# A change to a kernel

A Trainium2 kernel in raw Bass. Each change is traced through the code before it is run; then its result is given, and at the end why.

## The inputs

From the reference program:

~~~python
D_MODEL = 1024
BATCH = 1
SEQ = 512
DEPTH = 1
DEC_BATCH = 8
DEC_SEQ = 1
PAST_LEN = 1024
PAGE_SIZE = 128
N_META = 16
N_HEADS = 8
HEAD_DIM = 64
ATTN_WIDTH = N_HEADS * HEAD_DIM
N_IDX_HEADS = 8
IDX_DIM = 64
TOPK_MAX = 256
N_BUCKETS = 32
MAX_DISTANCE = 128
POOL_WINDOWS = (2, 4, 8, 16)
POOL_GROUPS = 4
POOL_WIDTH = D_MODEL // 2
POOL_GROUP_DIM = POOL_WIDTH // POOL_GROUPS
POOL_STATE = 15
N_EXPERTS = 32
TOP_EXPERTS = 4
D_EXPERT = D_MODEL
SWIGLU_LIMIT = 7.0
SWIGLU_ALPHA = 1.702
MOE_BLOCK = 64
Q_BLOCK = 128
EPS = 1e-6
SEG_WIDTHS = (ATTN_WIDTH, ATTN_WIDTH, ATTN_WIDTH, N_IDX_HEADS * IDX_DIM, IDX_DIM, N_IDX_HEADS, POOL_WIDTH, D_MODEL, D_MODEL)
IN_WIDTH = sum(SEG_WIDTHS)
kernel_name = 'dsa_pool_moe_hybrid_step'
_drawn_inputs = setup_inputs
def setup_inputs(seed: int = 0) -> dict:
    key = jax.random.key(seed)
    ks = jax.random.split(key, 24)
    f32 = jnp.float32
    n_pages = PAST_LEN // PAGE_SIZE
    n_used = DEC_BATCH * n_pages
    n_pool = n_used + n_used // 4
    def nrm(k, shape, scale):
        return jax.random.normal(k, shape, f32) * scale
    return {
        'x_prompt': nrm(ks[0], (BATCH, SEQ, D_MODEL), 1.0),
        'x_sample': nrm(ks[1], (DEC_BATCH, DEC_SEQ, D_MODEL), 1.0),
        'cache_k': nrm(ks[2], (DEPTH, n_pool, PAGE_SIZE, N_HEADS, HEAD_DIM), 1.0),
        'cache_v': nrm(ks[3], (DEPTH, n_pool, PAGE_SIZE, N_HEADS, HEAD_DIM), 1.0),
        'cache_kidx': nrm(ks[4], (DEPTH, n_pool, PAGE_SIZE, IDX_DIM), 1.0),
        'state_pool': nrm(ks[5], (DEPTH, DEC_BATCH, POOL_STATE, POOL_WIDTH), 1.0),
        'page_table': jax.random.permutation(ks[6], n_pool)[:n_used].reshape(DEC_BATCH, n_pages).astype(jnp.int32),
        'meta_tokens': nrm(ks[7], (N_META, D_MODEL), 1.0),
        'rel_bias': nrm(ks[8], (N_BUCKETS, N_HEADS), 0.5),
        'g_mix': 1.0 + nrm(ks[9], (DEPTH, D_MODEL), 0.05),
        'w_in': nrm(ks[10], (DEPTH, D_MODEL, IN_WIDTH), D_MODEL ** -0.5),
        'w_pool_mix': nrm(ks[11], (DEPTH, POOL_GROUPS, POOL_GROUP_DIM, POOL_GROUP_DIM), POOL_GROUP_DIM ** -0.5),
        'pool_scale': 1.0 + nrm(ks[12], (DEPTH, POOL_WIDTH), 0.05),
        'w_br_attn': nrm(ks[13], (DEPTH, ATTN_WIDTH, D_MODEL), ATTN_WIDTH ** -0.5),
        'w_br_pool': nrm(ks[14], (DEPTH, POOL_WIDTH, D_MODEL), POOL_WIDTH ** -0.5),
        'w_out': nrm(ks[15], (DEPTH, D_MODEL, D_MODEL), D_MODEL ** -0.5),
        'g_ffn': 1.0 + nrm(ks[16], (DEPTH, D_MODEL), 0.05),
        'w_router': nrm(ks[17], (DEPTH, D_MODEL, N_EXPERTS), D_MODEL ** -0.5),
        'b_router': nrm(ks[18], (DEPTH, N_EXPERTS), 0.01),
        'w_gate_up': nrm(ks[19], (DEPTH, N_EXPERTS, D_MODEL, 2 * D_EXPERT), D_MODEL ** -0.5),
        'b_gate_up': nrm(ks[20], (DEPTH, N_EXPERTS, 2 * D_EXPERT), 0.01),
        'w_down': nrm(ks[21], (DEPTH, N_EXPERTS, D_EXPERT, D_MODEL), D_EXPERT ** -0.5),
        'b_down': nrm(ks[22], (DEPTH, N_EXPERTS, D_MODEL), 0.01),
        'g_final': 1.0 + nrm(ks[23], (D_MODEL,), 0.05),
    }
def setup_inputs(seed=0):
    import zlib
    import numpy as np
    out = dict(_drawn_inputs(seed))
    spreads = {}
    factors = {'b_gate_up': 8.0, 'b_down': 8.0}
    for name, (base, spread) in spreads.items():
        noise = np.random.default_rng([zlib.crc32(name.encode()), seed]).standard_normal(out[name].shape)
        drawn = base * np.exp(spread * noise) if base else spread * noise
        out[name] = jnp.asarray(drawn.astype(out[name].dtype))
    for name, factor in factors.items():
        out[name] = (out[name] * factor).astype(out[name].dtype)
    return out
~~~

## The kernel

This version passes the check below. Parts that the changes do not touch are left out, as marked.

~~~python
from contextlib import ExitStack
import concourse.bass as bass
import numpy as np
from concourse import mybir
F32 = mybir.dt.float32
BF16 = mybir.dt.bfloat16
I32 = mybir.dt.int32
U32 = mybir.dt.uint32
ALU = mybir.AluOpType
ACT = mybir.ActivationFunctionType
AX = mybir.AxisListType
POOL = mybir.EngineType.Pool
SP = mybir.EngineType.SP
P = 128
D = 1024
KD = D // P
META, SEQ, NS = 16, 512, 8
NP_ = META + SEQ
NT = NP_ + NS
HALF = NT // 2
NTILE = 5
# ... lines 22 to 31 left out
NE, TOPE = 32, 4
CAP = 96
SLOTS = 128
GRP = 32
PASSES = -(-NT // CAP)
SELS = NE + 1
ROUNDS = 3
SEG = 512
# ... lines 40 to 53 left out
def build_step(nc, xT, xnat, consts, g_mix, w_mt, w_wi, w_v, w_mix, pool_scale, w_bra, w_brp, w_out,
# ... lines 55 to 58 left out
    with ctx:
        def sb(name, shape, dt=F32):
            return ctx.enter_context(nc.sbuf_tensor(name, shape, dt))
        def sem(name):
            return ctx.enter_context(nc.semaphore(name))
        def dram(name, shape, dt=F32):
            return nc.dram_tensor(name, shape, dt).ap()
# ... lines 66 to 72 stand in the diff
        KI = sb("region_ki", [P, NT])
        WR = sb("region_w", [P, 4 * 1024])
        cst = sb("cst", [P, C_W])
        ones = sb("ones", [P, P])
# ... lines 77 to 86 left out
        idx_i = [sb(f"idx_i{n}", [P, 1], I32) for n in range(2)]
        cnt_i = sb("cnt_i", [1, 8], I32)
        pt_sb = sb("pt_sb", [1, NS * NPAGE], I32)
        choices = sb("choices", [P, NTILE * SELS * 3])
# ... lines 91 to 97 stand in the diff
            v = region[:, at:at + n]
            names = "abcd"[:len(shape)]
            if len(shape) == 1:
                return v
            return v.rearrange(f"p ({' '.join(names)}) -> p {' '.join(names)}", **dict(zip(names[1:], shape[1:])))
        def slot(n):
            return n * RING
# ... lines 105 to 108 left out
        tokid = cst[:, C_TOK:C_TOK + NTILE]
        trash = cst[:, C_TRASH:C_TRASH + 1]
# ... lines 111 to 123 left out
        attnT = part(X1, 0, 4, NT)
        kiT = KI[:, :]
        vN = part(VN, 0, NTILE, AW)
        wring = part(WR, 0, 4, 1024)
# ... lines 128 to 135 stand in the diff
        wi_sb = part(W6, slot(2) + 3824, KD, H)
        vexp = part(W6, slot(2) + 2208, 2, AW)
        pt = [part(W6, slot(2) + 512 * n, 512) for n in range(4)]
        causal0 = part(W6, slot(2) + 2048, P)
# ... lines 140 to 158 left out
        wo = [part(W6, slot(n), KD, 512) for n in range(2)]
        def xn(t):
            return part(QK, D * t, D) if t < 4 else part(VN, 0, D)
# ... lines 162 to 169 stand in the diff
        rt_log = part(WR, 2048, NTILE, NE)
        rt_eq = part(WR, 2208, NTILE, TOPE, NE)
        rt_eg = part(WR, 2848, NTILE, TOPE, NE)
        rt_m = part(WR, 3488, NTILE, NE)
        rt_g = part(WR, 3648, NTILE, NE)
        rt_e = part(WR, 3808, NTILE, 8)
# ... lines 176 to 189 stand in the diff
        up_t = [part(XR, 2176 + 4 * SEG * n + SEG, SEG) for n in range(2)]
        sg_t = [part(XR, 2176 + 4 * SEG * n + 2 * SEG, SEG) for n in range(2)]
        act_t = [part(XR, 2176 + 4 * SEG * n + 3 * SEG, SEG) for n in range(2)]
        yf = part(W6, 0, NTILE, D)
# ... lines 194 to 209 left out
        gcol = [small(206 + n) for n in range(2)]
        spare = small(208)
        unused = [small(209 + n) for n in range(2)]
        top_v = part(WR, 3936, NTILE, 8)
        top_i = part(WR, 3976, NTILE, 8).bitcast(U32)
        PS = ctx.enter_context(nc.psum_tensor("PS", [P, 8, 512], F32))
        PSF = PS[:, :, :].rearrange("p a b -> p (a b)")
        def bank(n, w=512, at=0):
            return PSF[:, 512 * n + at:512 * n + at + w]
# ... lines 219 to 221 left out
        PTB = [bank(2), bank(3)]
        L_g = [bank(4, 256), bank(5, 256)]
        L_n = [bank(6, 1)[0:32], bank(7, 1)[0:32]]
# ... lines 225 to 239 stand in the diff
        kv_full = [sem(f"kv_full{n}") for n in range(2)]
        r_full = [sem(f"ring_full{n}") for n in range(6)]
        gath = [sem(f"gathered{n}") for n in range(2)]
# ... lines 243 to 258 left out
        def link(eng, ins, name, count):
            count[0] += 1
            ins.then_inc(S[name], 1)
            eng.wait_ge(S[name], count[0])
        block = ctx.enter_context(nc.Block())
        @block.sync
        def _(sp):
            def item(n):
                if n >= 4:
                    sp.wait_ge(S["proj_done"], job_of(n - 4) + 1)
# ... lines 269 to 276 left out
            def pages(n):
                if n >= 2:
                    sp.wait_ge(S["kvu"], n - 1)
# ... lines 280 to 282 left out
                for j, page in enumerate(found):
                    sp.dma_start(kv[n % 2][:, j, :], cache[bass.ds(page, 1)].rearrange("a p x -> (a p) x")).then_inc(kv_full[n % 2], 16)
# ... lines 285 to 287 left out
            sp.dma_start(gmix_sb, g_mix).then_inc(S["gmix_in"], 16)
            sp.dma_start(pt_sb[:, :], page_table).then_inc(S["small_in"], 16)
            sp.dma_start(psc_sb, pool_scale).then_inc(S["small_in"], 16)
            sp.dma_start(wi_sb, w_wi).then_inc(S["small_in"], 16)
# ... lines 292 to 306 stand in the diff
            sp.dma_start(strip, bias_strip).then_inc(S["strip_in"], 16)
            sp.wait_ge(S["dots_ready"], len(DOTS))
            sp.wait_ge(S["zi_set"], 16 * 16)
            sp.dma_start(o_state, state[:, 1:, :]).then_inc(S["out_done"], 16)
# ... lines 311 to 317 stand in the diff
            sp.wait_ge(S["dots_ready"], len(DOTS) + 1)
            sp.dma_start(bias_sb, bias_s).then_inc(S["bias_in"], 16)
# ... lines 320 to 324 left out
            sp.dma_start(o_kT, kT).then_inc(S["out_done"], 16)
            sp.dma_start(o_kiT, kiT[0:64, :]).then_inc(S["out_done"], 16)
            sp.wait_ge(S["pool_done"], PG)
            sp.dma_start(o_v[0:4 * P].rearrange("(t p) x -> p t x", p=P), vN[:, 0:4, :]).then_inc(S["out_done"], 16)
            sp.dma_start(o_v[4 * P:NT], vN[0:TAIL, 4, :]).then_inc(S["vtail_out"], 16)
            sp.wait_ge(S["vtail_out"], 16)
            for b in range(NS):
                sp.dma_start(vexp[8 * (b % 4):8 * (b % 4) + 8, b // 4, :], o_v[NP_ + b].partition_broadcast(8)).then_inc(S["vnew_in"], 16)
# ... lines 333 to 337 left out
            def ring_load(c, e):
                if c < 4:
                    src = w_gu[bass.ds(e, 1), c].rearrange("a p x -> (a p) x")
                else:
# ... lines 342 to 348 stand in the diff
            sp.wait_ge(S["ao_taken"], NTILE)
            for n in range(N_MT + 4 + 3 * KD, ITEMS):
                item(n)
            for t in range(NTILE):
                sp.dma_start(xn(t)[0:TROWS[t]], xnat[t * P:t * P + TROWS[t]]).then_inc(S["xn_in"], 16)
            for c in range(2, 6):
                ring_load(c, 0)
            sp.wait_ge(S["proj_done"], J_A + KD)
            sp.dma_start(gffn, g_ffn.partition_broadcast(P)).then_inc(S["late_in"], 16)
            sp.dma_start(gfin, g_final.partition_broadcast(P)).then_inc(S["late_in"], 16)
            sp.dma_start(rt_br, b_router.partition_broadcast(P)).then_inc(S["late_in"], 16)
            for t in range(NTILE):
                sp.wait_ge(S["dve_taken"], KD + t + 1)
                sp.dma_start(y_acc[t * P:t * P + TROWS[t]], xn(t)[0:TROWS[t]]).then_inc(S["acc_init"], 16)
                sp.wait_ge(S["hf_done"], t + 1)
                sp.dma_start(h_rows[t * P:t * P + TROWS[t]], hf(t)[0:TROWS[t]]).then_inc(S["acc_init"], 16)
            for c in range(2):
                ring_load(c, 0)
# ... lines 367 to 373 stand in the diff
                    sp.wait_ge(S["round_done"], (b * NE + e - 1) * ROUNDS + 1)
                    ring_load(0, e)
                    sp.wait_ge(S["round_done"], (b * NE + e - 1) * ROUNDS + 2)
# ... lines 377 to 384 stand in the diff
            experts(0, 1)
            sp.wait_ge(S["cnt_ready"], 1)
            most = sp.value_load(cnt_i[0:1, 0:1], min_val=0, max_val=NT)
# ... lines 388 to 393 left out
            for t in range(NTILE):
                sp.wait_ge(S["fin_y"], t + 1)
                sp.dma_start(o_y[t * P:t * P + TROWS[t]], yf[0:TROWS[t], t, :]).then_inc(S["out_done"], 16)
            sp.wait_ge(S["out_done"], 16 * (4 + NTILE))
        @block.gpsimd
        def _(po):
            n = [0]
            po.wait_ge(S["cst_in"], 16)
            po.memset(ones[:, :], 1.0).then_inc(S["ones_set"], 1)
            po.memset(eps_t, EPS).then_inc(S["eps_set"], 1)
            po.wait_ge(S["ones_set"], 1)
# ... lines 405 to 407 left out
            for b in range(NS):
                _, found = nc.values_load_multi_w_load_instructions(pt_sb[0:1, NPAGE * b:NPAGE * b + NPAGE], [POOL], min_val=0, max_val=NPOOL - 1)
                for g, page in enumerate(found):
                    lo = 64 * (b % 2)
                    po.dma_start(kidx[lo:lo + 64, b // 2, g * PAGE:g * PAGE + PAGE], cache_kiT[bass.ds(page, 1)].rearrange("a p x -> (a p) x"))\
                        .then_inc(S["kidx_in"], 16)
# ... lines 414 to 422 left out
                po.tensor_copy(kidx[64 * r:64 * r + 64, :, PAST], kiT[64 * r:64 * r + 64, NP_ + r:NT:2]).then_inc(S["kinew_set"], 1)
# ... lines 424 to 429 left out
            po.tensor_scalar(wblk[0:64], wsel, wcol[0:64], None, ALU.mult).then_inc(S["wblk_done"], 1)
# ... lines 431 to 443 left out
            for g in range(PG):
# ... lines 445 to 454 left out
                link(po, po.tensor_tensor(sd, pT[:, g, PAD + NP_:PAD + NT], st[:, :, 14], ALU.add), "po_step", n)
                for k in range(2, w):
                    link(po, po.tensor_tensor(sd, sd, st[:, :, 15 - k], ALU.add), "po_step", n)
                link(po, po.tensor_tensor(src[:, PAD:2 * PAD], src[:, PAD:2 * PAD], rcnt[:, g, :], ALU.mult), "po_step", n)
                link(po, po.tensor_scalar(src[:, 2 * PAD:], src[:, 2 * PAD:], 1.0 / w, None, ALU.mult), "po_step", n)
                po.dma_start(o_pT[:, g, :], pT[:, g, PAD + NP_ - 15:PAD + NT]).then_inc(S["ztmp_in"], 16)
                po.wait_ge(S["ztmp_in"], 16 * (g + 1))
                po.tensor_tensor(pT[:, g, PAD:], src[:, PAD:], pT[:, g, PAD:], ALU.subtract).then_inc(S["pool_done"], 1)
                po.wait_ge(S["pool_done"], g + 1)
# ... lines 464 to 468 left out
            po.wait_ge(S["qz_done"], 1)
            po.memset(qT[0:64], 0.0).then_inc(S["qz_zero"], 1)
            po.wait_ge(S["qz_zero"], 1)
            for d in range(KD):
                po.wait_ge(S["act_taken"], J_GATE + 3 * d + 2)
                po.tensor_tensor(sbb[:, d, :], sbb[:, d, :], btmp, ALU.mult).then_inc(S["b_mult"], 1)
                po.wait_ge(S["b_mult"], d + 1)
# ... lines 476 to 480 left out
            for i, (t, h) in enumerate(HEADS):
                if i == 1:
                    po.wait_ge(S["attn_s_done"], 2)
                if h == 0 and t:
                    po.wait_ge(S["mask_done"], t)
                if i >= 2:
                    po.wait_ge(S["lgp_done"], i - 1)
                r, w = ROWS[t], KEYS[t]
                m = causal0 if t == 0 else score[:, SCORE_AT[t]:SCORE_AT[t] + w]
                po.tensor_tensor(mb[i % 2][0:r, 0:w], m[0:r], strip[0:r, h, 512 - P * t:512 - P * t + w], ALU.add)\
                    .then_inc(S["mb_done"], 1)
                po.wait_ge(S["mb_done"], i + 1)
            po.wait_ge(S["m_done"], KD)
            link(po, po.memset(zrow[0:CAP], 0.0), "po_step", n)
            for a in range(2):
                po.dma_start(y_acc[NT:NT + CAP, 512 * a:512 * a + 512], zrow[0:CAP]).then_inc(scat[a], 16)
                po.wait_ge(scat[a], 16)
# ... lines 498 to 510 stand in the diff
                with po.Fori(0, NE // 2) as i:
                    for u in range(2):
# ... lines 513 to 519 left out
                        po.sem_inc(S["pool_may"], 1)
                        po.indirect_dma_start(y_acc, bass.IndirectOffsetOnAxis(ap=idx_i[u][0:CAP, :], axis=0),
                                              ysc[u][0:CAP], None, compute_op=ALU.add).then_inc(scat[u], 16)
# ... lines 523 to 532 left out
        def _(act):
            def take(j, dst, src, func=ACT.Copy, scale=1.0):
                act.wait_ge(S["proj_done"], j + 1)
# ... lines 536 to 545 left out
            act.wait_ge(S["proj_done"], 1)
# ... lines 547 to 654 left out
            def experts(b):
                hTe_out(b * SELS + 1)
                with act.Fori(0, NE // 2) as i:
                    for u in range(2):
                        e = i * 2 + u
                        ne = b * NE + e
# ... lines 661 to 690 left out
        def _(pe):
# ... lines 692 to 913 left out
            def hf_turn(t):
                r = TROWS[t]
                if t:
                    pe.wait_ge(S["hfT_taken"], t)
                pe.wait_ge(S["hf_done"], t + 1)
                for k in range(KD):
                    mm = pe.transpose(PSF[:, 3072 + r * k:3072 + r * k + r], hf(t)[0:r, P * k:P * k + P], ident[0:r, 0:r])
                mm.then_inc(S["hfT_ready"], 1)
            def route(t):
                r = TROWS[t]
                pe.wait_ge(S["hfT_taken"], t + 1)
                if t >= 2:
                    pe.wait_ge(S["log_taken"], t - 1)
                for k in range(KD):
                    mm = pe.matmul(bank(4 + t % 2, NE)[0:r], hfT[t % 2][:, k, 0:r], wr_sb[:, k, :], start=(k == 0), stop=(k == KD - 1))
                mm.then_inc(S["router_ready"], 1)
            for t in range(NTILE):
# ... lines 931 to 935 left out
                mm.then_inc(S["proj_done"], 1)
# ... lines 937 to 943 left out
            pe.wait_ge(S["m_ready"], 1)
            pe.matmul(bank(6, NE * NTILE), tri, rt_m.rearrange("p t e -> p (t e)"), start=True, stop=False)
            pe.matmul(bank(6, NE * NTILE), ones[:, :], rt_before[:, 0:NTILE, :].rearrange("p t e -> p (t e)"), start=False, stop=True)
            pe.matmul(bank(6, NE, NE * NTILE), ones[:, :], rt_before[:, NTILE, :], start=True, stop=True).then_inc(S["rank_ready"], 1)
            pe.wait_ge(S["gtr_ready"], 1)
            for t in range(4):
                pe.transpose(bank(7, P, P * t)[0:NE], rt_g[:, t, :], ident)
            pe.wait_ge(S["log_taken"], NTILE)
            pe.transpose(bank(5, P)[0:NE], rt_g[:, 4, :], ident).then_inc(S["gtr_ready"], 1)
# ... lines 953 to 959 stand in the diff
                pe.wait_ge(gath[u], half * 16)
                for k in range(KD):
                    mm = pe.transpose(bank(5 + k // 4, CAP, CAP * (k % 4)), xg[u][0:CAP, P * k:P * k + P], ident[0:CAP, 0:CAP])
                mm.then_inc(S["xt_ready"], 1)
            def weights(c):
# ... lines 965 to 975 stand in the diff
                    for j, (q, g) in enumerate(((0, 0), (0, 1), (0, 2), (1, 2))):
                        pe.matmul(bank(3)[GRP * j:GRP * j + GRP], actT[:, k, GRP * g:GRP * g + GRP], w_dn[:, k, 512 * q:512 * q + 512],
                                  start=(k == 0), stop=(k == KD - 1))
            def down_rest(ks):
                for k in ks:
                    for j, (q, g) in enumerate(((2, 0), (2, 1), (3, 0), (3, 1))):
                        mm = pe.matmul(bank(4, 256)[GRP * j:GRP * j + GRP], actT[:, k, GRP * g:GRP * g + GRP], w_dn[:, k, 256 * q:256 * q + 256],
                                       start=(k == 0), stop=(k == KD - 1))
                mm.then_inc(S["down_done"], 1)
            def experts(b):
# ... lines 986 to 999 stand in the diff
                        pe.wait_ge(r_full[2], (ne + 1) * 16)
                        pe.wait_ge(r_full[3], (ne + 1) * 16)
                        gu_round(bank(1), ((2, 0), (2, 1), (2, 2), (3, 2)))
                        gu_round(bank(2), ((1, 0), (1, 1), (3, 0), (3, 1)))
                        pe.wait_ge(S["act_full"], ne * 2 + 1)
# ... lines 1005 to 1011 left out
                        pe.wait_ge(S["actT_ready"], ne * 2 + 1)
                        pe.wait_ge(S["y_ready"], ne + 1)
                        pe.wait_ge(r_full[4], (ne + 1) * 16)
                        down_wide(range(4))
                        pe.wait_ge(S["act_full"], ne * 2 + 2)
# ... lines 1017 to 1020 left out
                        pe.wait_ge(S["actT_ready"], ne * 2 + 2)
                        pe.wait_ge(r_full[5], (ne + 1) * 16)
# ... lines 1023 to 1031 left out
            pe.wait_ge(S["bd_in"], 16)
            pe.wait_ge(S["gT_done"], 1)
            for t in range(NTILE):
# ... lines 1035 to 1038 left out
                mm.then_inc(S["gb_ready"], 1)
        @block.vector
        def _(dve):
            n = [0]
            L = lambda ins: link(dve, ins, "dve_step", n)
            dve.memset(pT[:, :, 0:PAD], 0.0)
            dve.memset(pool_a[:, 0:PAD], 0.0)
# ... lines 1046 to 1057 stand in the diff
            for k in range(KD):
                dve.scalar_tensor_tensor(out=hT[:, k, :], in0=x_in[:, k, :], scalar=gmix_sb[:, k:k + 1], in1=KI[:, :],
                                         op0=ALU.mult, op1=ALU.mult).then_inc(S["h_done"], 1)
            dve.wait_ge(S["act_taken"], J_WI + 1)
            for i, (t, h) in enumerate(DOTS):
                dve.wait_ge(S["relu_done"], i + 1)
# ... lines 1064 to 1066 left out
                if h == 0:
                    dve.tensor_scalar(sc, rl, wi_nat[0:r, t, h:h + 1], None, ALU.mult).then_inc(S["acc_done"], 1)
                else:
                    dve.wait_ge(S["acc_done"], i)
                    dve.scalar_tensor_tensor(out=sc, in0=rl, scalar=wi_nat[0:r, t, h:h + 1], in1=sc,
                                             op0=ALU.mult, op1=ALU.add).then_inc(S["acc_done"], 1)
            dve.wait_ge(S["dots_ready"], len(DOTS) + 2)
            dve.tensor_copy(score_s[0:NS], PSF[0:NS, 4 * 512:4 * 512 + KEYS_S]).then_inc(S["sidx_taken"], 1)
            dve.wait_ge(S["sidx_taken"], 1)
# ... lines 1076 to 1080 left out
            dve.tensor_scalar(score_s[0:NS], score_s[0:NS], (NONCAUSAL + TAKEN) / 2, OUT, ALU.is_gt, ALU.mult).then_inc(S["smask_done"], 1)
            dve.wait_ge(S["Lqk_done"], 1)
            dve.wait_ge(S["slot5_set"], 1)
            dve.wait_ge(S["bias_in"], 16)
# ... lines 1085 to 1088 left out
            dve.tensor_reduce(mx2, lg_s, AX.X, ALU.max).then_inc(S["lgs_done"], 1)
            dve.wait_ge(S["mxT_ready"], 1)
            L(dve.tensor_reduce(mq, bank(7, P)[0:2].rearrange("g (j x) -> g x j", j=4), AX.X, ALU.max))
            dve.tensor_scalar(mq4.rearrange("g (j x) -> g j x", j=4), mq.unsqueeze(1).broadcast_to([2, 4, 32]), -1.0, None, ALU.mult)\
                .then_inc(S["mq_done"], 1)
            dve.wait_ge(S["mb_ready"], 1)
            dve.tensor_copy(nmx2, bank(7, 2, P)).then_inc(S["nmax_s"], 1)
# ... lines 1096 to 1100 left out
                dve.tensor_scalar(sc, sc, (NONCAUSAL + TAKEN) / 2, OUT, ALU.is_gt, ALU.mult).then_inc(S["mask_done"], 1)
# ... lines 1102 to 1105 left out
                dve.tensor_scalar(lg_s[:, g, :], lg_s[:, g, :], rs2[:, g:g + 1], None, ALU.mult).then_inc(S["ps_norm"], 1)
# ... lines 1107 to 1130 left out
                dve.tensor_scalar(p, p, rsum[0:ROWS[t], i:i + 1], None, ALU.mult).then_inc(S["p_norm"], 1)
            for i, (t, h) in enumerate(HEADS):
# ... lines 1133 to 1135 left out
                if i >= 4:
                    dve.wait_ge(S["pt_ready"], i - 3)
                dve.tensor_tensor_reduce(lg[i % 4][0:r, 0:w], SB_[i % 2][0:r, 0:w], mb[i % 2][0:r, 0:w], -1.0, 3.0e38,
                                         ALU.add, ALU.min, nmax[0:r, i:i + 1]).then_inc(S["lgp_done"], 1)
# ... lines 1140 to 1142 left out
            dve.wait_ge(S["b_mult"], KD)
            for d in range(KD):
                j = J_A + d
                dve.wait_ge(S["proj_done"], j + 1)
                m = sga[:, d, :].rearrange("p (a b) -> p a b", a=2)
                dve.tensor_tensor(m, PB[j % 2][:, :, 0:HALF], m, ALU.mult).then_inc(S["dve_taken"], 1)
                dve.wait_ge(S["dve_taken"], d + 1)
                dve.tensor_tensor(sga[:, d, :], sga[:, d, :], sbb[:, d, :], ALU.add).then_inc(S["m_done"], 1)
            def norm_rows(t):
                r = TROWS[t]
                dve.wait_ge(S["row_ms"], 2 * t + 2)
                L(dve.reciprocal(rms[0:r, t:t + 1], rms[0:r, t:t + 1]))
                dve.scalar_tensor_tensor(out=hf(t)[0:r], in0=xn(t)[0:r], scalar=rms[0:r, t:t + 1], in1=gffn[0:r],
                                         op0=ALU.mult, op1=ALU.mult).then_inc(S["hf_done"], 1)
            def find(t):
                r = TROWS[t]
                dve.wait_ge(S["router_ready"], t + 1)
                dve.tensor_tensor(rt_log[0:r, t, :], bank(4 + t % 2, NE)[0:r], rt_br[0:r], ALU.add).then_inc(S["log_taken"], 1)
                dve.wait_ge(S["log_taken"], t + 1)
                L(dve.max(out=top_v[:, t, :], in_=rt_log[:, t, :]))
                L(dve.max_index(out=top_i[:, t, :], in_max=top_v[:, t, :], in_values=rt_log[:, t, :]))
            dve.wait_ge(S["xn_in"], 16 * NTILE)
            for t in range(NTILE):
                j, r = J_WO + t, TROWS[t]
                dve.wait_ge(S["proj_done"], j + 1)
                x1 = xn(t)[0:r].rearrange("p (a b) -> p a b", a=2)
                dve.tensor_tensor(x1, PB[j % 2][0:r], x1, ALU.add).then_inc(S["dve_taken"], 1)
                if t == 0:
                    dve.wait_ge(S["late_in"], 48)
# ... lines 1172 to 1179 stand in the diff
            find(NTILE - 2)
            find(NTILE - 1)
            L(dve.tensor_copy(rt_e, top_i[:, :, :]))
            dve.tensor_tensor(rt_w, top_v[:, :, 0:TOPE], top_v[:, :, 0:1].broadcast_to([P, NTILE, TOPE]), ALU.subtract).then_inc(S["sel_ready"], 1)
# ... lines 1184 to 1188 left out
            for t in range(NTILE):
                ins = dve.tensor_tensor(rt_before[:, t + 1, :], rt_before[:, t, :], rt_m[:, t, :], ALU.add)
                if t < NTILE - 1:
                    L(ins)
            ins.then_inc(S["m_ready"], 1)
            dve.wait_ge(S["sel_ready"], 2)
            L(dve.tensor_reduce(sum4, rt_w, AX.X, ALU.add))
            L(dve.reciprocal(sum4, sum4))
            L(dve.tensor_tensor(rt_w, rt_w, sum4.unsqueeze(2).broadcast_to([P, NTILE, TOPE]), ALU.mult))
# ... lines 1198 to 1204 stand in the diff
                                       op0=ALU.add, op1=ALU.mult))
            L(dve.tensor_scalar(posv[:, :, 0:NE], rt_eg[:, :, 0, :], -1.0, None, ALU.add))
            L(dve.tensor_reduce(rt_cnt[0:1, 0:1], bank(6, NE, NE * NTILE)[0:1], AX.X, ALU.max))
# ... lines 1208 to 1210 left out
            dve.sem_inc(S["cnt_ready"], 1)
            dve.wait_ge(S["gtr_ready"], 2)
            dve.wait_ge(S["hfT_ready"], NTILE)
# ... lines 1214 to 1231 stand in the diff
                with dve.Fori(0, NE // 2) as i:
                    for u in range(2):
# ... lines 1234 to 1263 stand in the diff
            experts(0)
            with dve.Fori(1, PASSES) as b:
                with dve.If(b * CAP < most):
                    dve.tensor_scalar(iota_b, iota_b, float(CAP), None, ALU.add).then_inc(S["slots_moved"], 1)
                    dve.wait_ge(S["slots_moved"], b)
                    experts(b)
            def fin_row(t):
# ... lines 1271 to 1273 left out
                dve.scalar_tensor_tensor(out=yf[0:r, t, :], in0=yf[0:r, t, :], scalar=rms2[0:r, t:t + 1], in1=gfin[0:r],
                                         op0=ALU.mult, op1=ALU.mult).then_inc(S["fin_y"], 1)
            for t in range(NTILE):
                r = TROWS[t]
                dve.wait_ge(yf_full[t], 16)
                dve.wait_ge(S["gb_ready"], t + 1)
                y2 = yf[0:r, t, :].rearrange("p (a b) -> p a b", a=2)
                dve.tensor_tensor(y2, PB[t % 2][0:r], y2, ALU.add).then_inc(S["fin_gb"], 1)
# ... lines 1282 to 1308 left out
def kernel(**inputs):
# ... lines 1310 to 1318 left out
    w_mt = np.concatenate([tiles(qi), tiles(np.concatenate([ki, ki], axis=1)), tiles(k), tiles(q), tiles(p), gates])
    def rows4(w):
        return w.reshape(4, P, KD, P).transpose(2, 1, 0, 3).reshape(KD, P, 512)
# ... lines 1322 to 1327 stand in the diff
        "consts": constants(),
        "g_mix": x["g_mix"][0].reshape(KD, P).T,
        "w_mt": w_mt.reshape(-1, P, KD * P),
# ... lines 1331 to 1333 left out
        "pool_scale": x["pool_scale"][0].reshape(PG, P).T,
        "w_bra": rows4(x["w_br_attn"][0]),
        "w_brp": rows4(x["w_br_pool"][0]),
# ... lines 1337 to 1343 stand in the diff
        "g_ffn": x["g_ffn"][0],
        "g_final": x["g_final"],
# ... lines 1346 to 1375 left out
~~~

## The check

Each version is built for the chip and then run in the instruction-level simulator with its race detector on. The run must end, and the outputs must be finite and agree with the reference within bounds. A version can fail by a data race, a semaphore race, a deadlock, NaN or inf, wrong values, a read of memory that it has not written, or a refusal by the build. The simulator fills memory that was never written with NaN and refuses most reads of bytes that still belong to an earlier tile.

## Change 1, to the kernel above

~~~diff
--- before.py
+++ after.py
@@ -66,7 +66,6 @@
         y_acc = dram("y_acc", (NT + CAP, D))
         h_rows = dram("h_rows", (NT + CAP, D))
         wi_row = dram("wi_row", (NS, H))
-        b_terms = dram("b_terms", (3, NE, 2 * D), BF16)
         W6 = sb("weight_ring", [P, 6 * RING])
         X1 = sb("region_x1", [P, KD * NT])
         X2 = sb("region_x2", [P, KD * NT])
@@ -91,7 +90,7 @@
         with ExitStack() as early:
             HR, QK, QI, VN = [early.enter_context(nc.sbuf_tensor(name, [P, n], F32)) for name, n in
                               (("region_h", KD * NT), ("region_qk", 8 * NT), ("region_qi", 4 * NT), ("region_v", NTILE * AW))]
-        XR = sb("region_experts", [P, 2176 + 9 * SEG])
+        XR = sb("region_experts", [P, 2176 + 14 * SEG])
         actT = sb("act_turned", [P, KD, CAP])
         def part(region, at, *shape):
             n = int(np.prod(shape))
@@ -128,8 +127,6 @@
         w_v_sb = part(W6, slot(5), KD, AW)
         kv = [part(W6, slot(n), NPAGE, AW) for n in range(2)]
         pT = part(W6, slot(2), PG, PAD + NT)
-        b_nat = part(W6, slot(1), SEG)
-        b_cut = [part(W6, slot(1) + SEG + SEG // 2 * n, SEG // 2).bitcast(BF16) for n in range(3)]
         pool_a = part(W6, slot(2) + 2208, PAD + NT)
         pool_b = part(W6, slot(2) + 2760, PAD + NT)
         mix_sb = part(W6, slot(2) + 3312, PG, P)
@@ -162,8 +159,6 @@
         def hf(t):
             return part(X2, D * t, D) if t < 4 else part(VN, D, D)
         zrow = part(VN, 2 * D, 512)
-        b_rows = part(VN, 0, D).bitcast(BF16)
-        pick3 = part(VN, 2 * D, GRP // 2).bitcast(BF16)
         hfT = [part(QI, n * 1024, KD, P) for n in range(2)]
         gffn = part(WR, 0, D)
         gfin = part(WR, D, D)
@@ -176,14 +171,16 @@
         rt_w = part(WR, 3848, NTILE, TOPE)
         rt_br = part(WR, 3872, NE)
         rt_cnt = part(WR, 3904, NE)
-        rt_before = part(XR, 0, NTILE + 1, NE)
+        rt_before = part(XR, 1024, NTILE + 1, NE)
         posv = part(X1, 4 * D, NTILE, SELS)
-        gx = part(choices, 0, NTILE, SELS, 3)
+        gx = choices[:, :].bitcast(BF16).rearrange("p (t e x) -> p t e x", t=NTILE, e=SELS)
         gT = part(X2, 700, NTILE, P)
         bd_sb = part(X2, 1340, D)
         xg = [part(X1, D * n, D) for n in range(2)]
         ysc = [part(X1, D * (2 + n), D) for n in range(2)]
-        cmpm = [part(XR, NTILE * SLOTS * n, NTILE, SLOTS) for n in range(2)]
+        cmpm = [part(XR, NTILE * SLOTS // 2 * n, NTILE * SLOTS // 2).bitcast(BF16).rearrange("p (t s) -> p t s", t=NTILE) for n in range(2)]
+        b_rows = part(XR, 2176 + 8 * SEG, ROUNDS * SEG)
+        b_wide = part(XR, 2176 + 11 * SEG, ROUNDS, SEG)
         hTe = part(XR, 1280, KD, CAP)
         iota_b = part(XR, 2048, SLOTS)
         gate_t = [part(XR, 2176 + 4 * SEG * n, SEG) for n in range(2)]
@@ -225,15 +222,15 @@
         O_g = [bank(5), bank(6)]
         AO = [bank(4), bank(5)]
         names = """Lqk_done acc_done acc_init actT_ready act_full act_taken all_added ao_taken as_ready
-        attn_s_done b_kept b_mult b_rows_in b_split bd_in bgu_in bias_in causal_done clamp_done cmp_ready
+        attn_s_done b_mult b_rows_in b_wide_done bd_in bias_in biased causal_done clamp_done cmp_ready
         cnt_ready cst_in dots_ready down_done dve_step dve_taken eps_set exp_done exps_done fin_gb fin_rs
-        fin_sq fin_y gT_done gated gb_ready gmix_in gtr_ready hTe_ready h_done hfT_ready hfT_taken hf_done
-        idx_ready kidx_in kinew_set kvu late_in lgp_done lgs_done log_taken m_done m_ready mask_done mb_done
-        mb_ready mq_done mxT_ready nmax_s og_ready om_done ones_set out_done p_norm po_step pool_done pool_may
-        pool_pad proj_done psT_ready ps_norm pt_ready pt_taken ptz_done pv_pair qi_zero qz_done qz_zero
-        rank_ready relu_done round_done router_ready row_ms rows_zero s_ready sel_ready sidx_taken sig_done
+        fin_sq fin_y gT_done gated gb_ready gcol_set gmix_in gtr_ready hTe_ready h_done hfT_ready hfT_taken
+        hf_done idx_ready kidx_in kinew_set kvu late_in lgp_done lgs_done log_taken m_done m_ready mask_done
+        mb_done mb_ready mq_done mxT_ready nmax_s og_ready om_done ones_set out_done p_norm po_step pool_done
+        pool_may pool_pad proj_done psT_ready ps_norm pt_ready pt_taken ptz_done pv_pair qi_zero qz_done
+        qz_zero rank_ready relu_done round_done router_ready row_ms s_ready sel_ready sidx_taken sig_done
         slot5_set slot_ready slots_moved small_in smask_done sq_done stT_in strip_in sums_ready turned
-        unused_done up_done vnew_in vtail_out wblk_done wcol_in wi_out wo0_in wo1_in wv_in xn_in xt_ready
+        unused_done up_full vnew_in vtail_out wblk_done wcol_in wi_out wo0_in wo1_in wv_in xn_in xt_ready
         y_ready zero_rows zi_set zq_done zq_zero ztmp_in""".split()
         S = {n: sem(n) for n in names}
         w_full = [sem(f"w_full{n}") for n in range(4)]
@@ -292,15 +289,11 @@
             sp.dma_start(mix_sb, w_mix).then_inc(S["small_in"], 16)
             sp.dma_start(wr_sb[:, :, :], w_router).then_inc(S["small_in"], 16)
             sp.dma_start(bias_new, bias_n).then_inc(S["small_in"], 16)
-            sp.dma_start(b_nat, b_gu).then_inc(S["bgu_in"], 16)
             for n in range(4):
                 item(n)
             sp.wait_ge(S["small_in"], 96)
             sp.wait_ge(S["h_done"], KD)
             sp.dma_start(stT, stateT).then_inc(S["stT_in"], 16)
-            sp.wait_ge(S["b_split"], 3)
-            for n in range(3):
-                sp.dma_start(b_terms[n].rearrange("e (c x) -> (e c) x", x=SEG), b_cut[n]).then_inc(S["b_kept"], 16)
             sp.dma_start(w_v_sb, w_v).then_inc(S["wv_in"], 16)
             for n in range(4, 9):
                 item(n)
@@ -311,7 +304,6 @@
             for n in range(9, 12):
                 item(n)
             pages(0)
-            sp.wait_ge(S["b_kept"], 48)
             pages(1)
             for n in range(12, N_MT):
                 item(n)
@@ -342,7 +334,7 @@
                     src = w_down[bass.ds(e, 1), c - 4].rearrange("a p x -> (a p) x")
                 sp.dma_start(W6[:, slot(c):slot(c + 1)], src).then_inc(r_full[c], 16)
             def bias_load(e):
-                sp.dma_start(b_rows[0:3, :], b_terms[:, bass.ds(e, 1), :].rearrange("t a x -> t (a x)")).then_inc(S["b_rows_in"], 16)
+                sp.dma_start(b_rows[0:P:GRP, :], b_gu[bass.ds(e, 1)].rearrange("a j x -> (a j) x")).then_inc(S["b_rows_in"], 16)
             sp.wait_ge(S["kvu"], 2 * NS)
             sp.dma_start(wo[0], w_out[0]).then_inc(S["wo0_in"], 16)
             sp.dma_start(wo[1], w_out[1]).then_inc(S["wo1_in"], 16)
@@ -367,7 +359,7 @@
             sp.wait_ge(S["acc_init"], 16 * 2 * NTILE)
             sp.wait_ge(S["hfT_ready"], NTILE)
             sp.dma_start(bd_sb[0:NE], b_down).then_inc(S["bd_in"], 16)
-            sp.wait_ge(S["rows_zero"], 1)
+            sp.wait_ge(S["gT_done"], 1)
             bias_load(0)
             def experts(b, first):
                 with sp.Fori(first, NE) as e:
@@ -377,8 +369,9 @@
                     ring_load(2, e)
                     sp.wait_ge(S["round_done"], (b * NE + e - 1) * ROUNDS + 3)
                     ring_load(1, e)
+                    ring_load(3, e)
+                    sp.wait_ge(S["b_wide_done"], b * NE + e)
                     bias_load(e)
-                    ring_load(3, e)
                     for c in range(2):
                         sp.wait_ge(S["down_done"], (b * NE + e - 1) * 2 + c + 1)
                         ring_load(4 + c, e)
@@ -498,13 +491,11 @@
                 po.dma_start(h_rows[NT:NT + CAP, 512 * a:512 * a + 512], zrow[0:CAP]).then_inc(S["zero_rows"], 16)
             po.wait_ge(S["zero_rows"], 32)
             po.wait_ge(S["acc_init"], 16 * 2 * NTILE)
-            po.memset(b_rows, 0.0).then_inc(S["rows_zero"], 1)
-            link(po, po.memset(pick3, 0.0), "po_step", n)
-            po.memset(pick3[0:3], 1.0).then_inc(S["rows_zero"], 1)
             def gather(b, e, u):
                 po.wait_ge(S["idx_ready"], b * SELS + e + 1)
                 po.sem_inc(S["pool_may"], 1)
-                po.indirect_dma_start(xg[u][0:CAP], None, h_rows, bass.IndirectOffsetOnAxis(ap=idx_i[u][0:CAP, :], axis=0))\
+                po.indirect_dma_start(xg[u][0:CAP], None, h_rows, bass.IndirectOffsetOnAxis(ap=idx_i[u][0:CAP, :], axis=0),
+                                      bounds_check=NT - 1, oob_is_err=False)\
                     .then_inc(gath[u], 16)
             def experts(b):
                 gather(b, 0, 0)
@@ -953,7 +944,7 @@
             def pick(n, e, u):
                 pe.wait_ge(S["cmp_ready"], n)
                 for t in range(NTILE):
-                    mm = pe.matmul(bank(6, 3, 400 + 8 * u), cmpm[u][:, t, :], gx[:, t, bass.ds(e, 1), :].rearrange("p a x -> p (a x)"),
+                    mm = pe.matmul(bank(6, 6, 400 + 8 * u), cmpm[u][:, t, :], gx[:, t, bass.ds(e, 1), :].rearrange("p a x -> p (a x)"),
                                    start=(t == 0), stop=(t == NTILE - 1))
                 mm.then_inc(S["slot_ready"], 1)
             def turn_rows(n, half, u):
@@ -965,11 +956,9 @@
                 return W6[:, slot(c):slot(c + 1)].rearrange("p (k x) -> p k x", k=KD)
             w_dn = W6[:, slot(4):slot(6)].rearrange("p (k x) -> p k x", k=KD)
             def gu_round(out, units):
-                for j, (c, g) in enumerate(units):
-                    pe.matmul(out[GRP * j:GRP * j + GRP], pick3[:, :], b_rows[:, SEG * c:SEG * c + SEG], start=True, stop=False)
                 for k in range(KD):
                     for j, (c, g) in enumerate(units):
-                        mm = pe.matmul(out[GRP * j:GRP * j + GRP], hTe[:, k, GRP * g:GRP * g + GRP], weights(c)[:, k, :], start=False, stop=(k == KD - 1))
+                        mm = pe.matmul(out[GRP * j:GRP * j + GRP], hTe[:, k, GRP * g:GRP * g + GRP], weights(c)[:, k, :], start=(k == 0), stop=(k == KD - 1))
                 mm.then_inc(S["round_done"], 1)
             def down_wide(ks):
                 for k in ks:
@@ -986,14 +975,12 @@
                 pick(b * SELS + 1, 0, 0)
                 turn_rows(b * SELS + 1, b * (NE // 2 + 1) + 1, 0)
                 pe.wait_ge(S["gT_done"], 1)
-                pe.wait_ge(S["rows_zero"], 2)
                 with pe.Fori(0, NE // 2) as i:
                     for u in range(2):
                         e = i * 2 + u
                         ne = b * NE + e
                         pe.wait_ge(r_full[0], (ne + 1) * 16)
                         pe.wait_ge(r_full[1], (ne + 1) * 16)
-                        pe.wait_ge(S["b_rows_in"], (ne + 1) * 16)
                         pe.wait_ge(S["hTe_ready"], b * SELS + e + 1)
                         gu_round(bank(0), ((0, 0), (0, 1), (0, 2), (1, 2)))
                         pick(b * SELS + e + 2, e + 1, 1 - u)
@@ -1046,12 +1033,6 @@
             dve.memset(pool_b[:, 0:PAD], 0.0).then_inc(S["pool_pad"], 1)
             for hp in range(2):
                 dve.memset(qi_v[hp][64 - 64 * hp:128 - 64 * hp], 0.0).then_inc(S["qi_zero"], 1)
-            dve.wait_ge(S["bgu_in"], 16)
-            dve.tensor_copy(b_cut[0], b_nat).then_inc(S["b_split"], 1)
-            for n_ in range(2):
-                dve.wait_ge(S["b_split"], n_ + 1)
-                L(dve.tensor_tensor(b_nat, b_nat, b_cut[n_], ALU.subtract))
-                dve.tensor_copy(b_cut[n_ + 1], b_nat).then_inc(S["b_split"], 1)
             dve.wait_ge(S["act_taken"], 1)
             L(dve.reciprocal(KI[:, :], KI[:, :]))
             dve.wait_ge(S["gmix_in"], 16)
@@ -1172,8 +1153,10 @@
                     L(dve.memset(rt_log, 0.0))
                     L(dve.memset(posv, -1.0))
                     L(dve.memset(gx, 0.0))
-                    L(dve.tensor_copy(gx[:, :, 0:NE, 0], tokid.unsqueeze(2).broadcast_to([P, NTILE, NE])))
-                    L(dve.memset(gx[:, :, 0:NE, 1], 1.0))
+                    L(dve.tensor_copy(gx[:, :, 0:NE, 0], tokid[:, 0:1].unsqueeze(2).broadcast_to([P, NTILE, NE])))
+                    for t_ in range(1, NTILE):
+                        L(dve.memset(gx[:, t_, 0:NE, 1], float(t_)))
+                    L(dve.memset(gx[:, :, 0:NE, 2], 1.0))
                 norm_rows(t)
                 if t >= 2:
                     find(t - 2)
@@ -1198,7 +1181,10 @@
             L(dve.tensor_tensor(rt_eg, rt_eq, rt_w.unsqueeze(3).broadcast_to([P, NTILE, TOPE, NE]), ALU.mult))
             dve.tensor_reduce(rt_g, rt_eg.rearrange("p t k e -> p t e k"), AX.X, ALU.add).then_inc(S["gtr_ready"], 1)
             dve.wait_ge(S["gtr_ready"], 1)
-            L(dve.tensor_copy(gx[:, :, 0:NE, 2], rt_g))
+            L(dve.tensor_copy(gx[:, :, 0:NE, 3], rt_g))
+            L(dve.tensor_tensor(rt_eg[:, :, 1, :], rt_g, gx[:, :, 0:NE, 3], ALU.subtract))
+            L(dve.tensor_copy(gx[:, :, 0:NE, 4], rt_eg[:, :, 1, :]))
+            L(dve.tensor_tensor(gx[:, :, 0:NE, 5], rt_eg[:, :, 1, :], gx[:, :, 0:NE, 4], ALU.subtract))
             dve.wait_ge(S["m_ready"], 1)
             dve.wait_ge(S["rank_ready"], 1)
             L(dve.scalar_tensor_tensor(out=rt_eg[:, :, 0, :], in0=bank(6, NTILE * NE).rearrange("p (t e) -> p t e", t=NTILE), scalar=1.0, in1=rt_m,
@@ -1214,18 +1200,25 @@
             dve.wait_ge(S["acc_init"], 16 * 2 * NTILE)
             L(dve.tensor_copy(gT[0:NE, 0:4, :], bank(7)[0:NE].rearrange("p (t x) -> p t x", t=4)))
             L(dve.tensor_copy(gT[0:NE, 4, :], bank(5, P)[0:NE]))
+            L(dve.memset(b_rows, 0.0))
             dve.memset(act_t[1][64:P], 0.0).then_inc(S["gT_done"], 1)
             def compare(e, u):
                 dve.tensor_tensor(cmpm[u], iota_b.unsqueeze(1).broadcast_to([P, NTILE, SLOTS]),
                                   posv[:, :, bass.ds(e, 1)].broadcast_to([P, NTILE, SLOTS]), ALU.is_equal).then_inc(S["cmp_ready"], 1)
             def index(nsel, u):
                 dve.wait_ge(S["slot_ready"], nsel)
-                sl = bank(6, 3, 400 + 8 * u)
-                dve.scalar_tensor_tensor(out=unused[u][0:CAP], in0=trash[0:CAP], scalar=sl[0:CAP, 1:2], in1=trash[0:CAP], op0=ALU.mult, op1=ALU.subtract)\
+                sl = bank(6, 6, 400 + 8 * u)
+                dve.scalar_tensor_tensor(out=unused[u][0:CAP], in0=trash[0:CAP], scalar=sl[0:CAP, 2:3], in1=trash[0:CAP], op0=ALU.mult, op1=ALU.subtract)\
                     .then_inc(S["unused_done"], 1)
-                dve.wait_ge(S["unused_done"], nsel)
-                dve.tensor_tensor(idx_i[u][0:CAP, :], sl[0:CAP, 0:1], unused[u][0:CAP], ALU.subtract)
-                dve.tensor_copy(gcol[u], sl[:, 2:3]).then_inc(S["idx_ready"], 1)
+                dve.wait_ge(S["unused_done"], 2 * nsel - 1)
+                dve.scalar_tensor_tensor(out=unused[u][0:CAP], in0=sl[0:CAP, 1:2], scalar=-float(P), in1=unused[u][0:CAP], op0=ALU.mult, op1=ALU.add)\
+                    .then_inc(S["unused_done"], 1)
+                dve.wait_ge(S["unused_done"], 2 * nsel)
+                dve.tensor_tensor(idx_i[u][0:CAP, :], sl[0:CAP, 0:1], unused[u][0:CAP], ALU.subtract).then_inc(S["idx_ready"], 1)
+                dve.tensor_reduce(gcol[u], sl[:, 3:6], AX.X, ALU.add).then_inc(S["gcol_set"], 1)
+            def widen(n):
+                dve.wait_ge(S["b_rows_in"], n * 16)
+                dve.stream_shuffle(b_wide.rearrange("p r x -> p (r x)"), b_rows, [0] * GRP).then_inc(S["b_wide_done"], 1)
             def experts(b):
                 compare(0, 0)
                 index(b * SELS + 1, 0)
@@ -1234,30 +1227,41 @@
                         e = i * 2 + u
                         ne = b * NE + e
                         compare(e + 1, 1 - u)
+                        widen(ne + 1)
+                        dve.wait_ge(S["b_wide_done"], ne + 1)
                         dve.wait_ge(S["round_done"], ne * ROUNDS + 1)
-                        dve.tensor_scalar(gate_t[0], bank(0), 7.0, None, ALU.min).then_inc(S["clamp_done"], 1)
+                        dve.tensor_tensor(gate_t[0], bank(0), b_wide[:, 0, :], ALU.add).then_inc(S["biased"], 1)
+                        dve.wait_ge(S["biased"], ne * 4 + 1)
+                        dve.tensor_scalar(gate_t[0], gate_t[0], 7.0, None, ALU.min).then_inc(S["clamp_done"], 1)
                         if u == 0:
                             dve.wait_ge(scat[1], (b * (NE // 2) + i + 1) * 16)
                         else:
                             dve.wait_ge(scat[0], (b * (NE // 2) + i + 2) * 16)
                         index(b * SELS + e + 2, 1 - u)
+                        dve.wait_ge(S["gcol_set"], b * SELS + e + 1)
                         dve.wait_ge(S["sig_done"], ne * 2 + 1)
                         dve.scalar_tensor_tensor(out=gate_t[0], in0=gate_t[0], scalar=gcol[u], in1=sg_t[0], op0=ALU.mult, op1=ALU.mult)\
                             .then_inc(S["gated"], 1)
                         dve.wait_ge(S["round_done"], ne * ROUNDS + 2)
-                        dve.tensor_scalar(up_t[0], bank(1), 7.0, -7.0, ALU.min, ALU.max).then_inc(S["up_done"], 1)
+                        dve.tensor_tensor(up_t[0], bank(1), b_wide[:, 1, :], ALU.add).then_inc(S["biased"], 1)
+                        dve.wait_ge(S["biased"], ne * 4 + 2)
+                        dve.tensor_scalar(up_t[0], up_t[0], 7.0, -7.0, ALU.min, ALU.max).then_inc(S["up_full"], 1)
                         dve.wait_ge(S["gated"], ne * 2 + 1)
-                        dve.wait_ge(S["up_done"], ne * 2 + 1)
+                        dve.wait_ge(S["up_full"], ne * 2 + 1)
                         dve.scalar_tensor_tensor(out=act_t[0], in0=up_t[0], scalar=1.0, in1=gate_t[0], op0=ALU.add, op1=ALU.mult)\
                             .then_inc(S["act_full"], 1)
                         dve.wait_ge(S["round_done"], ne * ROUNDS + 3)
-                        dve.tensor_scalar(gate_t[1][0:64], bank(2)[0:64], 7.0, None, ALU.min).then_inc(S["clamp_done"], 1)
-                        dve.tensor_scalar(up_t[1][0:64], bank(2)[64:P], 7.0, -7.0, ALU.min, ALU.max).then_inc(S["up_done"], 1)
+                        dve.tensor_tensor(gate_t[1][0:64], bank(2)[0:64], b_wide[0:64, 2, :], ALU.add).then_inc(S["biased"], 1)
+                        dve.wait_ge(S["biased"], ne * 4 + 3)
+                        dve.tensor_scalar(gate_t[1][0:64], gate_t[1][0:64], 7.0, None, ALU.min).then_inc(S["clamp_done"], 1)
+                        dve.tensor_tensor(up_t[1][0:64], bank(2)[64:P], b_wide[64:P, 2, :], ALU.add).then_inc(S["biased"], 1)
+                        dve.wait_ge(S["biased"], ne * 4 + 4)
+                        dve.tensor_scalar(up_t[1][0:64], up_t[1][0:64], 7.0, -7.0, ALU.min, ALU.max).then_inc(S["up_full"], 1)
                         dve.wait_ge(S["sig_done"], ne * 2 + 2)
                         dve.scalar_tensor_tensor(out=gate_t[1][0:64], in0=gate_t[1][0:64], scalar=gcol[u][0:64], in1=sg_t[1][0:64],
                                                  op0=ALU.mult, op1=ALU.mult).then_inc(S["gated"], 1)
                         dve.wait_ge(S["gated"], ne * 2 + 2)
-                        dve.wait_ge(S["up_done"], ne * 2 + 2)
+                        dve.wait_ge(S["up_full"], ne * 2 + 2)
                         dve.scalar_tensor_tensor(out=act_t[1][0:64], in0=up_t[1][0:64], scalar=1.0, in1=gate_t[1][0:64],
                                                  op0=ALU.add, op1=ALU.mult).then_inc(S["act_full"], 1)
             most = dve.value_load(cnt_i[0:1, 0:1], min_val=0, max_val=NT)
@@ -1322,6 +1326,7 @@
     i = np.arange(P)
     strip = x["rel_bias"][buckets(512 + i[:, None] - np.arange(STRIP)[None, :])].transpose(0, 2, 1)
     dist = PAST - (256 * (i[:, None] // 32) + np.arange(256)[None, :])
+    bgu = x["b_gate_up"][0].reshape(NE, 4, SEG)
     arrays = {
         "xT": rows.T.reshape(KD, P, NT).transpose(1, 0, 2),
         "xnat": rows,
@@ -1337,7 +1342,7 @@
         "w_out": x["w_out"][0].reshape(KD, P, 2, 512).transpose(2, 1, 0, 3),
         "w_router": x["w_router"][0].reshape(KD, P, NE).transpose(1, 0, 2),
         "b_router": x["b_router"][0],
-        "b_gu": x["b_gate_up"][0].reshape(P, SEG),
+        "b_gu": bgu[:, ((0, 2, 1), (0, 2, 1), (0, 2, 3), (1, 3, 3))].reshape(NE, 4, ROUNDS * SEG),
         "w_gu": x["w_gate_up"][0].reshape(NE, KD, P, 4, SEG).transpose(0, 3, 2, 1, 4).reshape(NE, 4, P, RING),
         "w_down": x["w_down"][0].reshape(NE, 2, 4, P, D).transpose(0, 1, 3, 2, 4).reshape(NE, 2, P, RING),
         "b_down": x["b_down"][0],
~~~

### Trace

1. The hunks, in order.
 - `b_terms` leaves DRAM.
 - `XR` grows from 6784 to 9344 words, which moves `actT`.
 - `b_nat`/`b_cut` leave slot 1. `b_rows`/`pick3` leave `VN`.
 - `rt_before` moves to XR 1024. `gx` becomes a bf16 view with six values per entry. `cmpm` becomes bf16. `b_rows` and `b_wide` are new in XR.
 - `b_kept`, `b_split`, `bgu_in`, `rows_zero` and `up_done` go. `b_wide_done`, `biased`, `gcol_set` and `up_full` come.
 - SP loses the split traffic and the `b_kept` wait before `pages(1)`. `bias_load` writes four rows after `gT_done` and `b_wide_done`.
 - Pool loses three memsets. Its gather gains `bounds_check=NT - 1`.
 - PE `pick` has width 6, and `gu_round` drops its bias matmuls.
 - DVE drops the split, fills `gx` differently, zeroes `b_rows`, changes `index`, and adds `widen` and the bias adds.
 - The host reorders `b_gu`.

2. Does the larger XR hit live data? The early regions span 4288+4288+2144+2560 = 13280 words. XR plus `actT` (768) is 10112, so if the freed space is reused there is no growth. XR then covers HR, QK (4288..8576) and QI up to 9344, and `actT` lies at 9344..10112. `VN` at 10720 (`xn(4)`, `hf(4)`, `zrow`) stays outside.

3. `b_rows` is XR 6272..7808, over `xn(1)` to `xn(3)`. Its first write, `L(dve.memset(b_rows, 0.0))`, follows the waits on `acc_init` 160 and `hfT_ready` 5. The DMAs out of `xn` are complete, and `norm_rows`, which read it after `row_ms`, posted `hf_done`, which SP waited for before each `acc_init` DMA out of `hf`. `b_wide` is 7808..9344, over the start of `hfT[0]`. It is written first by `widen(1)`, after `index(1, 0)` waited for `slot_ready`, which PE posts after all of its `route` matmuls. `actT` over `hfT` is written only after `act_full`. These overlays are ordered.

4. Inside XR: `cmpm` takes 320 words each (0..640), `rt_before` 1024..1216, `hTe` 1280..2048, `iota_b` 2048..2176, and `act_t[1]` ends at 6272. `b_rows` starts there, and `b_wide` ends at 9344, the exact size. No overlap.

5. Does `gx` fit and stay exact? 5·33·6 = 990 bf16 is 495 words, the size of `choices`. Column 0 holds `tokid[:, 0:1]`, at most 127 if it is the row number of tile 0 (the `constants()` lines are left out). Column 1 holds t up to 4, column 2 holds 1.0; all are exact in bf16. Columns 3 to 5 split the gate into three terms, the first residual formed in fp32 in `rt_eg[:, :, 1, :]`, whose earlier reader passed `gtr_ready`, and the second written straight into column 5. Each step is linked. Both `pick` operands are bf16, and the output of six fp32 ends at column 414 of bank 6.

6. Index arithmetic. Occupied slot: `unused` is trash·1 − trash = 0, then −128·t, so the index is p + 128t. Empty slot: −trash, then trash. `unused_done` rises twice per call; the waits are 2n−1 and 2n. For n=1 they are 1 and 2; for n=33, 65 and 66. The counts agree.

7. Does moving `idx_ready` ahead of `tensor_reduce(gcol[u], sl[:, 3:6])` expose bank 6 to PE? The old chain through the gather covered the gate read; now it does not. The next `pick` waits `cmp_ready` n+1, posted by a `compare` queued on DVE after the reduce. The Trainium skill's TensorE page calls the DVE queue strict FIFO. The compare's completion therefore follows the reduce. The other half of bank 6 is covered by the same signal.

8. `gcol_set`: expert e waits b·33+e+1, the count of the index call that filled `gcol[u]`. The call just issued fills the other column. The last expert of pass 0 waits 32 of 33, and pass 1 starts with 34. The next overwrite of `gcol[u]` comes after both `gated` waits.

9. Do skipped gather rows leave NaN in `xg`? Empty indices exceed 535 and are not fetched. `xg` covers X1 words 0..2047, inside `attnT` (4·536 = 2144), written on 128 partitions for the attention branch. Later, old token rows stay there. These are finite; their gate is 0, so activations are 0 and the trash rows receive zero. Whether the last tenant before `xg` is `attnT` or a sum buffer is in left-out lines, but either has been written.

10. Bias layout. Rounds use segments (0,0,0,1), (2,2,2,3), (1,1,3,3) over quadrants. The host tuples ((0,2,1),(0,2,1),(0,2,3),(1,3,3)) read by column give the same. `b_rows[0:P:GRP]` names partitions 0, 32, 64, 96, with the stride in dim 0, where the DMA takes partitions. Both sides are 4×1536. `[0] * GRP` copies each quadrant's first partition to all 32, and the memset makes the other rows of the input defined.

11. Bias flow. Load 0 follows `gT_done`, posted after the linked memset. Expert 1's load waits `b_wide_done` 1, expert 31's waits 31, and pass 1 expert 0's waits 32. Widening waits 16·(ne+1), with only one load in flight. Cycle? The SP load for ne waits for PE round 3 of ne−1 and for widen ne, both before DVE's `widen(ne+1)`. `gT_done` needs only transfers SP already issued. No cycle.

12. `gu_round` now starts with `k == 0` for each j. Each j is its own quadrant, and the PSUM page gives clearing per bank × quadrant. The four bias adds read one PSUM operand and one SBUF operand. The shifted one has `bank(2)[64:P]` with `b_wide[64:P]`, output at 0, so no pair of SBUF inputs straddles quadrants.

13. `biased` rises four times per expert, with waits 1, 2, 3, 4 beyond 4·ne, before each in-place clamp. PE reuses banks 0, 1 and 2 only after `act_full`, which follows `clamp_done`/`gated` and `up_full`. ACT reads `gate_t` after `clamp_done`, posted by the clamp, not the add.

14. Removed waits. `b_kept` guarded slot 1 only against `b_cut`, which is gone; `rows_zero` guarded buffers that no longer exist. PE no longer reads `b_rows`, so its `b_rows_in` wait has no purpose.

15. Nothing found fails. The riskiest new access is the bank 6 reduce after `idx_ready`, closed by the later `compare` whose `cmp_ready` PE awaits. Residual doubt lies in the builder's acceptance of the strided row load and of `stream_shuffle`, and in the hidden tenants of QI. The forecast is a pass.

Verdict before the run: it passes the check (chance of passing: 77 in 100).

### Result

The version failed with a data race.

~~~text
PsumBankConflict: PSUM bank conflict (core 0): PE WRITE(PS) and the earlier DVE READ(PS) both use PSUM bank 6, partitions 0-31, and nothing orders them: the earlier instruction is DVE instruction #515 and engine PE is only synchronized with DVE instructions through #514.
Prior Instruction I-8375 : DVE TensorReduce out=[dt.float32@smalls_set+206:[[212, 128], [1, 1]]] in=[dt.float32@PS_set+3475:[[4096, 128], [1, 3]]] op=AluOpType.add axis=AxisListType.X  update:S[gcol_set]++1
Current Instruction I-6248 :  PE Matmult out=[dt.float32@PS_set+3072:[[4096, 128], [1, 96]]] in=[dt.float32@cst_set:[[667, 96], [1, 96]], dt.float32@region_x1_set+512:[[4288, 96], [1, 128]]] start_tensor_calc=True stop_tensor_calc=True is_transpose=True tile_size=(128, 128) tile_position=(0, 0) 
~~~

## Trying a fix

The message pairs PE's transpose I-6248, a write to bank 6 (offset 3072), with the earlier DVE reduce I-8375, instruction #515, which reads `sl[:, 3:6]` at 3475 (3072 + 403) and posts only `gcol_set`. `turn_rows` puts transposes k = 4 to 7 into bank 6, after waiting on `gath[u]`, not on `cmp_ready`. That gather waits on `idx_ready`, which the change moved from the gate read to the index write before it. PE therefore knows DVE only through #514. Step 7 considered only the next `pick`. A repair can put the gate read before the increment that releases the gather. Swapping the last two instructions of `index` does this for every caller, with no extra wait on PE. The other printed reads in `index` already precede that increment.

~~~diff
--- before.py
+++ after.py
@@ -1215,6 +1215,6 @@
                     .then_inc(S["unused_done"], 1)
                 dve.wait_ge(S["unused_done"], 2 * nsel)
+                dve.tensor_reduce(gcol[u], sl[:, 3:6], AX.X, ALU.add).then_inc(S["gcol_set"], 1)
                 dve.tensor_tensor(idx_i[u][0:CAP, :], sl[0:CAP, 0:1], unused[u][0:CAP], ALU.subtract).then_inc(S["idx_ready"], 1)
-                dve.tensor_reduce(gcol[u], sl[:, 3:6], AX.X, ALU.add).then_inc(S["gcol_set"], 1)
             def widen(n):
                 dve.wait_ge(S["b_rows_in"], n * 16)
~~~

The reduce is now ahead of the instruction that posts `idx_ready`, so the chain through the gather and `gath[u]` carries both bank 6 reads to PE. Both semaphores still rise once per call, so every count holds, and `gcol[u]` is rewritten only after the `gated` waits. No space changes. The remaining risk is a fault hidden behind this early stop: skipped gather rows, the strided bias load, `stream_shuffle`, or the bias adds. A pass is more likely than not. Chance of passing: 80 in 100.

The patched version passed the check.

The run confirms the order at bank 6 and lets the changed expert path pass the check; the patched version was not run on a chip. The swap cures the fault. It gives up only the overlap of the reduce with the gather, which the old order did not have either. The try speaks of "both bank 6 reads", but `index` reads bank 6 four times, in four instructions, and the chain through the gather now carries all four to PE.

## Why change 1 failed

The deciding rule is that any two engines' accesses to one PSUM bank and quadrant need an order, even at disjoint columns; it is on the Trainium skill's PSUM page. Before the change `idx_ready` sat on the gate copy, the last read of bank 6.

An overlap on the chip would raise `PSUM_COLLISION`, by that page. Only the gather's latency, about 2 µs by the DMA page, separates the accesses, so an actual overlap is unlikely and not run.

The trace in hindsight. Step 7 went wrong. It stated the deciding fact, "The old chain through the gather covered the gate read; now it does not", and then closed the question with "The next `pick` waits `cmp_ready` n+1". It assumed without checking that `pick` is the only PE writer of bank 6 in the expert loop. Its sentence on the other half of bank 6 holds only for the columns that `pick` writes for the other `u`; the columns from 0 to 383, which `turn_rows` writes, are not covered by that signal.

Step 15 named the right access but repeated the wrong closing line.

Step 3 is incomplete: `b_wide` at 7808 to 9344 also covers the end of `xn(3)`, up to 8384, besides the start of `hfT[0]`. The waits given there for `xn` cover that part as well, so no fault follows.

To carry over. When a semaphore increment moves ahead of a PSUM read, list every instruction of another engine that reads or writes that bank in the same quadrants, at any column and with computed bank numbers worked out. Trace each one's own wait chain back, and check that it reaches an increment that is posted only once the read is complete.
